# A change to a kernel

A Trainium2 kernel in raw Bass. Each change is traced through the code before it is run; then its result is given, and at the end why.

## The inputs

From the reference program:

~~~python
D_MODEL = 1024
BATCH = 1
SEQ = 256
DEPTH = 1
D_RNN = 1024
RNN_BLOCKS = 8
RNN_BLOCK_W = D_RNN // RNN_BLOCKS
CONV_W = 4
LRU_C = 8.0
N_HEADS = 8
HEAD_DIM = 128
D_ATTN = N_HEADS * HEAD_DIM
ROT_DIM = HEAD_DIM // 4
ROPE_THETA = 500000.0
DILATED_GROUPS = ((128, 1), (512, 4), (2048, 16))
NEG_INF = -1e30
IN_WIDTHS = (D_RNN, D_RNN, D_ATTN, D_ATTN, D_ATTN, D_ATTN, D_MODEL, D_MODEL)
D_IN = sum(IN_WIDTHS)
IN_SPLITS = [int(s) for s in np.cumsum(IN_WIDTHS)[:-1]]
NORM_EPS = 1e-6
DEPTH_2 = 2
PLE_DIM = 256
D_FF = 2816
EPS = 1e-6
ROPE_THETA_2 = 10000.0
RET_THETA = 10000.0
N_NORMS = 7
A_HEADS = 4
A_DK = 128
A_DV = 128
A_CHUNK = 64
B_Q_HEADS = 8
B_KV_HEADS = 2
B_HEAD_DIM = 64
B_WINDOW = 128
B_BLOCK = 128
C_HEADS = 4
C_DK = 256
C_DV = 512
C_CHUNK = 128
N_EVEN = (DEPTH_2 + 1) // 2
N_ODD = DEPTH_2 // 2
A_KW = A_HEADS * A_DK
A_VW = A_HEADS * A_DV
B_QW = B_Q_HEADS * B_HEAD_DIM
B_KW = B_KV_HEADS * B_HEAD_DIM
EVEN_IN = 2 * A_KW + 2 * A_VW + B_QW + 2 * B_KW
def setup_inputs(seed=0):
    out = dict(first_inputs(seed))
    for name, value in second_inputs(seed + 1).items():
        if name != "x":
            out[name + "_2"] = value
    return out
def setup_inputs(seed=0):
    import zlib
    import numpy as np
    out = dict(_drawn_inputs(seed))
    spreads = {}
    factors = {'g_norm': 8.0,
     'b_mod': 4.484,
     'b_gate': 27.388,
     'conv_b': 7.419,
     'b_a': 63.762,
     'b_x': 50.495,
     'hgrn_lb_2': 6.031}
    for name, (base, spread) in spreads.items():
        noise = np.random.default_rng([zlib.crc32(name.encode()), seed]).standard_normal(out[name].shape)
        drawn = base * np.exp(spread * noise) if base else spread * noise
        out[name] = __import__('jax').numpy.asarray(drawn.astype(out[name].dtype))
    for name, factor in factors.items():
        out[name] = (out[name] * factor).astype(out[name].dtype)
    return out
~~~

## The kernel

This version passes the check below. Parts that the changes do not touch are left out, as marked.

~~~python
import math
from contextlib import ExitStack
import numpy as np
import concourse.bass as bass
from concourse import mybir
from concourse.alu_op_type import AluOpType as ALU
F32 = mybir.dt.float32
F32R = mybir.dt.float32r
I32 = mybir.dt.int32
ACT = mybir.ActivationFunctionType
AX_X = mybir.AxisListType.X
P = 128
SEQ, D = 256, 1024
TOK = SEQ // P
KC = D // P
UNIT = 2048
RING = 4
BANK = 512
EPS = 1e-6
NEG = -1e30
HEADS, HD = 8, 128
ROT1 = HD // 4
CONV_W = 4
# ... lines 24 to 31 left out
B_HEADS, B_HD, B_KV = 8, 64, 2
C_HEADS, C_DK, C_DV = 4, 256, 512
FREQ1, FREQB, FREQC = ROT1 // 2, B_HD // 2, C_DK // 2
FREQS = FREQ1 + FREQB + FREQC
# ... lines 36 to 38 left out
N_MOD1, N_MOD2 = 8, 4
U_IN, U_OUT = 32, 12
U_GATE = 20
# ... lines 42 to 50 left out
SLOTS = 8 * 11
HEAD_SLOT = 38
CONV = ((11, 12, 13), (51, 52, 53))
GATE_R, GATE_I, DECAY, GATED = (17, 57), (20, 59), (20, 60), (21, 61)
# ... lines 55 to 63 stand in the diff
SWA_MIXES = (15, 17, 20, 22)
ODD_Q, ODD_K, ODD_G0, ODD_G1, ODD_V0, ODD_V1, ODD_O0, ODD_O1 = range(8)
# ... lines 66 to 69 left out
COL, _at = {}, 0
for _name, _n in (("c", 8), ("g_norm", 8), ("b_mod", 16), ("conv_w", 32), ("conv_b", 8), ("b_a", 8),
                  ("b_x", 8), ("lam", 8), ("lb", 8)):
    COL[_name] = _at
    _at += _n
N_COLS = _at
SETUP = N_COLS + 8 + FREQS + P
def build(nc, io):
    with ExitStack() as ctx:
        def sem(name):
            return ctx.enter_context(nc.semaphore(name))
        base = [(nc.sbuf_usable_end - nc.sbuf_bytes_remaining + 31) // 32 * 32]
        def placed(name, shape, dtype, at):
            return nc.alloc_sbuf_tensor_at(name, shape, dtype, offset=at)
        def sb(name, shape, dtype=F32):
            at = base[0]
# ... lines 86 to 88 left out
        raw = sb("raw", [P, RING, UNIT])
        whi = sb("whi", [P, RING, UNIT], F32R)
        wlo = sb("wlo", [P, RING, UNIT], F32R)
        mod_raw = placed("mod_raw", [P, N_MOD1, UNIT], F32, base[0] - 8 * RING * UNIT)
        h = sb("h", [P, TOK, D])
        xn = sb("xn", [P, TOK, D])
        feeds = sb("feeds", [P, 2, KC, SEQ], F32R)
        feed_hi, feed_lo = feeds[:, 0, :, :], feeds[:, 1, :, :]
# ... lines 97 to 99 left out
        bgate = placed("bgate", [P, 2 * D], F32, g_at)
        sin_t = sb("sin_t", [P, TOK, FREQS])
        cos_t = sb("cos_t", [P, TOK, FREQS])
        c_act = sb("c_act", [P, KC])
        mod = sb("mod", [P, 16])
        scale_g = sb("scale_g", [P, KC])
# ... lines 106 to 117 left out
        rs = sb("rs", [P, 4])
# ... lines 119 to 131 left out
        cols, ident = setup[:, 0:N_COLS], setup[:, N_COLS + 8:SETUP - FREQS]
# ... lines 133 to 146 left out
        base[0] = pool_at
# ... lines 148 to 152 left out
        ang = placed("ang", [P, TOK, FREQS], F32, qk_at)
        trn = placed("trn", [P, TOK, FREQS], F32, qk_at + 4 * TOK * FREQS)
        red = placed("red", [P, TOK, FREQS], F32, qk_at + 8 * TOK * FREQS)
        mod_more = placed("mod_more", [P, 2, UNIT], F32, base[0] - 4 * TOK * D)
# ... lines 157 to 167 stand in the diff
        ig = sb("ig", [P, 4, SEQ])
        rope1_a = placed("rope1_a", [P, HEADS, 2, FREQ1], F32, yat_at)
        rope1_b = placed("rope1_b", [P, HEADS, 2, FREQ1], F32, yat_at + 8 * HEADS * FREQ1)
# ... lines 171 to 176 stand in the diff
        gate_part = placed("gate_part", [P, D], F32, w_ax_at)
        pt1 = sb("pt1", [P, 3 * P])
        bias1 = sb("bias1", [P, 3 * P])
        not0 = sb("not0", [P, SEQ])
        is0 = sb("is0", [P, SEQ])
        ones = sb("ones", [P, P])
        base[0] = pool_at
# ... lines 184 to 193 left out
        base[0] = pool_at
        base[0] = pool_at + 4 * TOK * D
# ... lines 196 to 225 left out
        base[0] = pool_at
# ... lines 227 to 235 left out
        acc = [ctx.enter_context(nc.psum_tensor(f"acc{t}", [P, 2 * BANK], F32)) for t in range(TOK)]
        turn = ctx.enter_context(nc.psum_tensor("turn", [P, 2, BANK], F32))
        aux = ctx.enter_context(nc.psum_tensor("aux", [P, 2, BANK], F32))
        setup_loaded = sem("setup_loaded")
        x_loaded = [sem(f"x_loaded{t}") for t in range(TOK)]
        block1_loaded = sem("block1_loaded")
        loaded = [sem(f"loaded{i}") for i in range(RING)]
# ... lines 243 to 246 left out
        hi_ready = sem("hi_ready")
        lo_ready = sem("lo_ready")
        unit_used = sem("unit_used")
# ... lines 250 to 261 stand in the diff
        turned = [sem(f"turned{i}") for i in range(2)]
        moved = [sem(f"moved{i}") for i in range(2)]
        fed_hi = sem("fed_hi")
# ... lines 265 to 271 left out
        c_ready, first_fed = sem("c_ready"), sem("first_fed")
# ... lines 273 to 302 left out
        def lanes(t):
# ... lines 304 to 321 stand in the diff
            return [ap[:, P * i:P * i + P] for i in range(n)]
# ... lines 323 to 325 left out
        def _(act):
            n = {"u": 0, "e": [0, 0], "first": 0, "used": 0, "tb": 0, "ss": 0, "h": 0, "ple": 0, "mix": 0, "pre": 0,
                 "scaled": 0, "made": 0}
            def hi(times=1, it=None):
                for _ in range(times):
                    u = n["u"]
                    n["u"] += 1
                    if u >= U_TOTAL:
# ... lines 334 to 343 stand in the diff
                n["e"][t] += 1
                if t == 0:
                    n["first"] += 1
                    act.wait_ge(first_sums, n["first"] if it is None else it + n["first"])
                else:
                    n["used"] += units
                    act.wait_ge(unit_used, n["used"] if it is None else it * RING + n["used"])
# ... lines 351 to 362 left out
            def next_turn(it=None):
                b, k = n["tb"] % 2, n["tb"] // 2
                n["tb"] += 1
                act.wait_ge(turned[b], (0 if it is None else it) + (k + 1))
                return b
            def feed(dst, t, parts=2):
                for i in range(parts):
                    b = next_turn()
                    act.activation(dst[:, 4 * i:4 * i + 4, lanes(t)],
                                   turn[:, b, :].rearrange("p (c s) -> p c s", c=4), ACT.Copy).then_inc(fed_hi, 1)
# ... lines 373 to 375 left out
            def load_gains(dst, src, signal):
                act.dma_start(dst[:, :], src.partition_broadcast(P)).then_inc(signal, 16)
# ... lines 378 to 409 stand in the diff
                    act.activation(xn[:, t, :], acc[t][:, :], ACT.Copy).then_inc(acc_free[t], 1)
                elif g == G_V:
                    sums(t)
                    act.activation(v1[:, t, :], acc[t][:, :], ACT.Copy).then_inc(acc_free[t], 1)
                elif g in (G_XZ0, G_XZ1):
                    sums(t)
                    act.activation(xn[:, t, 0:BANK], acc[t][:, 0:BANK], ACT.Copy).then_inc(staged_act, 1)
# ... lines 417 to 420 left out
                elif g in (G_GR, G_GA):
                    sums(t)
                    act.wait_ge(acc_free[t], n["e"][t])
                    dst = sgr if g == G_GR else sga
# ... lines 425 to 461 left out
            def gates(half, which):
# ... lines 463 to 473 left out
                if which == 1:
# ... lines 475 to 478 left out
                    for c in range(4):
                        act.activation(xr[:, c, CONV_W - 1:], rg[:, c, :], ACT.Tanh,
                                       scale=sp8[:, 4 * half + c:4 * half + c + 1]).then_inc(tanh_done, 1)
            def decays(half):
                act.wait_ge(tanh_done, 4 * half + 4)
                for c in range(4):
                    act.activation(rg[:, c, :], rg[:, c, :], ACT.Exp,
                                   scale=nsp8[:, 4 * half + c:4 * half + c + 1]).then_inc(
# ... lines 487 to 498 left out
            for s in range(SLOTS + 1):
                g, j = s // 8, s % 8
                if s == SLOTS:
                    hi()
                if s == HEAD_SLOT + 2 * (HEADS - 1):
# ... lines 504 to 516 stand in the diff
                    feed(feed_hi, 0)
                if j in (5, 6, 7) or (j == 0 and 0 < s < SLOTS and g != G_GA + 1):
                    hi()
# ... lines 520 to 839 left out
            def odd():
# ... lines 841 to 866 left out
                for s in range(8 * ODD_O1 + 2):
# ... lines 868 to 883 left out
                    if s in ODD_TURNS:
                        n["tb"] += 1
                        b = next_turn()
                        act.activation((qcT if s < 15 else kcT)[:, 4:8, lanes(ODD_TURNS[s])],
                                       turn[:, b, :].rearrange("p (c s) -> p c s", c=4), ACT.Copy)\
                            .then_inc(moved[b], 1)
# ... lines 890 to 897 left out
            embedding(1)
# ... lines 899 to 926 stand in the diff
                sp.dma_start(raw[:, j, :], io["units"][N_MOD1 + U_GATE + j]).then_inc(loaded[j], 16)
            for j in range(RING):
                wait_gate_used(sp, j)
                sp.dma_start(raw[:, j, :], io["units"][raw_of(U_GATE) + j]).then_inc(loaded[j], 16)
            with sp.Fori(0, U_TOTAL // RING - U_GATE // RING - 1) as it:
                for j in range(RING):
                    wait_rest(sp, U_GATE + j, it)
                    sp.dma_start(raw[:, j, :], io["units"][bass.ds(it * RING + (raw_of(U_GATE) + RING + j), 1)][0])\
                        .then_inc(loaded[j], 16)
            for u in range(U_TOTAL // RING * RING, U_TOTAL):
                wait_rest(sp, u - RING)
                sp.dma_start(raw[:, u % RING, :], io["units"][raw_of(u)]).then_inc(loaded[u % RING], 16)
            stages = 1 + 2 * 4
            for t in range(TOK):
                for half in range(2):
                    part = slice(BANK * half, BANK * half + BANK)
# ... lines 943 to 946 left out
        def _(pool):
# ... lines 948 to 980 left out
            def rstd_heads(i, heads, width):
                n["ssm"] += 1
                pool.wait_ge(sqm_ready, n["ssm"])
                step(pool.tensor_scalar(msm[:, i, 0:heads], ssm[:, i, 0:heads], 1.0 / width, EPS,
                                        ALU.mult, ALU.add))
                pool.tensor_tensor(rsm[:, i, 0:heads], msm[:, i, 0:heads], mhalf[:, 0:heads], ALU.pow)\
                    .then_inc(rstdm_ready, 1)
            step(pool.memset(mhalf[:, :], -0.5))
# ... lines 989 to 994 stand in the diff
            for layer in range(2):
                norms()
                if layer == 0:
                    pool.wait_ge(even_loaded, 16 * 5)
                    for t in range(TOK):
                        pool.wait_ge(silu_ready, t + 1)
                        pool.tensor_tensor(sga2[:, t, :, :], sga2[:, t, :, :],
                                           onorm_a[:, :].rearrange("p (o d) -> p o d", o=1)
                                           .to_broadcast([P, A_HEADS, P]), ALU.mult).then_inc(gated, 1)
                    for t in range(TOK):
                        rstd_heads(t, A_HEADS, P)
                else:
                    pool.wait_ge(odd_loaded, 16 * 2)
                    for pair in range(2):
                        for t in range(TOK):
                            pool.wait_ge(acc_free[t], gates_at[TOK * pair + t])
                            part = sgc[:, t, 2 * pair:2 * pair + 2, :]
# ... lines 1012 to 1023 left out
        def _(dve):
# ... lines 1025 to 1027 left out
            def mark(ins):
                n["step"] += 1
                ins.then_inc(dve_step, 1)
            def settle():
                dve.wait_ge(dve_step, n["step"])
            def lo(times=1, it=None):
                for _ in range(times):
                    u = n["u"]
                    n["u"] += 1
                    if u >= U_TOTAL:
                        return
                    dve.wait_ge(hi_ready, u + 1 if it is None else it * RING + (u + 1))
                    dve.tensor_tensor(wlo[:, u % RING, :], raw[:, u % RING, :],
                                      whi[:, u % RING, :].bitcast(F32), ALU.subtract).then_inc(lo_ready, 1)
# ... lines 1042 to 1052 left out
            def next_turn(it=None):
                b, k = n["tb"] % 2, n["tb"] // 2
                n["tb"] += 1
                dve.wait_ge(turned[b], k + 1 if it is None else it + (k + 1))
                return b
# ... lines 1058 to 1071 left out
            def next_rstd():
                i = n["rs"] % 4
                n["rs"] += 1
                dve.wait_ge(rstd_ready, n["rs"])
                return rs[:, i:i + 1]
# ... lines 1077 to 1090 left out
            def add_out(t, out, next_norm):
                r = next_rstd()
                for half in range(2):
                    ins = dve.scalar_tensor_tensor(h[:, t, halves[half]], out[:, halves[half]], r, h[:, t, halves[half]],
# ... lines 1095 to 1106 left out
            def rotate(t, heads, half, table, a, b, width):
# ... lines 1108 to 1116 left out
                dve.tensor_tensor(x, a[:, :, :, :], b[:, :, :, :], ALU.add).then_inc(staged_dve, 1)
            dve.wait_ge(setup_loaded, 16)
            lam = cols[:, COL["lam"]:COL["lam"] + KC]
            mark(dve.tensor_scalar(tiny[:, 0, :], lam, -1.0, None, ALU.mult))
            settle()
# ... lines 1122 to 1194 stand in the diff
                for t in range(TOK):
                    mark(dve.tensor_scalar(ang[:, t, ROPE1], invf[:, ROPE1], pos_f[:, t:t + 1], None, ALU.mult))
                    mark(dve.tensor_scalar(ang[:, t, FREQ1:], invf[:, FREQ1:], pos_f[:, TOK + t:TOK + t + 1], None,
                                           ALU.mult))
                settle()
            def reduced(table, shift):
                two_pi, parts = 2 * math.pi, []
                rest = two_pi
                for _ in range(3):
                    scale = 2.0 ** (7 - math.floor(math.log2(rest)))
                    parts.append(math.floor(rest * scale) / scale)
                    rest -= parts[-1]
                parts.append(rest)
                big = 1.5 * 2.0 ** 23
                mark(dve.tensor_scalar(trn[:, :, :], ang[:, :, :], 1.0 / two_pi, shift, ALU.mult, ALU.add))
                settle()
                mark(dve.tensor_scalar(trn[:, :, :], trn[:, :, :], big, big, ALU.add, ALU.subtract))
                settle()
                src = ang
                for part in parts:
                    mark(dve.scalar_tensor_tensor(red[:, :, :], trn[:, :, :], -part, src[:, :, :], ALU.mult, ALU.add))
                    settle()
                    src = red
                if shift:
                    mark(dve.tensor_scalar(red[:, :, :], red[:, :, :], math.pi / 2, None, ALU.add))
# ... lines 1220 to 1225 stand in the diff
                mark(dve.tensor_scalar(z, e, 2.0, None, ALU.add))
# ... lines 1227 to 1250 left out
                dve.wait_ge(block1_loaded, 16 * 4)
                mark(dve.tensor_copy(not0[:, :], pos_row[:, :]))
                settle()
# ... lines 1254 to 1261 stand in the diff
                n["pre"] += 1
# ... lines 1263 to 1271 left out
            def block1_sums(g, t):
# ... lines 1273 to 1278 left out
                elif g in (G_GR, G_GA):
                    sums(t)
                    dve.wait_ge(scores_ready, HEADS)
                    dst, at = (sgr, 0) if g == G_GR else (sga, D)
# ... lines 1283 to 1326 left out
            def conv(half, tap):
                dve.wait_ge(conv_begun, 4 * half + 4)
                for c in range(4):
                    f = COL["conv_w"] + 8 * tap + 4 * half + c
                    ins = dve.scalar_tensor_tensor(xc[:, c, :], xr[:, c, tap:tap + SEQ], cols[:, f:f + 1],
# ... lines 1332 to 1631 left out
            def even():
# ... lines 1633 to 1777 left out
                for t in range(TOK):
                    dve.wait_ge(rstdm_ready, t + 1)
                    for a in range(A_HEADS):
                        ins = dve.scalar_tensor_tensor(ymix[:, t, P * a:P * a + P], aux[:, t, P * a:P * a + P],
# ... lines 1782 to 1801 left out
            def odd():
# ... lines 1803 to 1812 left out
                def gate_out(k):
# ... lines 1814 to 1816 left out
                    for e in range(2):
                        y = sgc[:, t, 2 * pair + e, :]
                        ins = dve.scalar_tensor_tensor(y, aux[:, e, :], rsm[:, k, e:e + 1], y, ALU.mult, ALU.mult)
# ... lines 1820 to 1860 left out
        def _(pe):
# ... lines 1862 to 1870 left out
            def rounded(out, xh, xl, wh, first):
                pe.matmul(out, xh, wh, start=first, stop=False)
                pe.matmul(out, xl, wh, start=False, stop=False)
            def wide(u, i, t, it=None):
                s, out = u % RING, acc[t][:, BANK * (i // 2):BANK * (i // 2) + BANK]
                for k in range(4):
                    c, w = 4 * (i % 2) + k, slice(BANK * k, BANK * k + BANK)
                    rounded(out, feed_hi[:, c, lanes(t)], feed_lo[:, c, lanes(t)], whi[:, s, w], c == 0)
                rest(u, t, it)
                for k in range(4):
                    c, w = 4 * (i % 2) + k, slice(BANK * k, BANK * k + BANK)
                    last = pe.matmul(out, feed_hi[:, c, lanes(t)], wlo[:, s, w], start=False, stop=c == KC - 1)
                return last
# ... lines 1884 to 1906 left out
            def unit(u, t, it=None):
                if t == 0:
                    pe.wait_ge(hi_ready, u + 1 if it is None else it * RING + (u + 1))
# ... lines 1910 to 1912 left out
            def ends(ins, t, last):
                if t == 1:
                    ins.then_inc(unit_used, 1)
                elif last:
                    ins.then_inc(first_sums, 1)
            def turns(parts, it=None):
                b, k = n["tb"] % 2, n["tb"] // 2
                n["tb"] += 1
                if k:
                    pe.wait_ge(moved[b], k if it is None else it + k)
                for i, part in enumerate(parts):
                    last = pe.transpose(turn[:, b, P * i:P * i + P], part, ident[:, :])
                last.then_inc(turned[b], 1)
# ... lines 1926 to 1954 left out
            def group_deep(count, xh, xl, chunk, first, last, hooks):
                u0 = n["u"]
                n["u"] += count
                for t in range(TOK):
                    if first:
                        ready(t)
                    for i in range(count):
                        if hooked(count, i, t) and hooks[t] is not None:
                            hooks[t]()
                        unit(u0 + i, t)
                        ins = deep(u0 + i, i, t, xh, xl, chunk + 2 * i, first and i == 0, last and i == count - 1)
# ... lines 1966 to 2024 stand in the diff
                    feed_rows(xn[:, t, :], staged_dve, "dve")
                    if g == G_K and t == 1:
                        keys_turned.append(n["tb"] // 2)
                elif g in (G_XZ0, G_XZ1):
                    n["act"] += 1
                    pe.wait_ge(staged_act, n["act"])
                    turns(chunks(xn[:, t, 0:BANK]))
                    pe.wait_ge(acc_free[t], g + 1)
                    turns(chunks(xn[:, t, BANK:D]))
                elif g == G_GA:
                    pe.wait_ge(mixed_read, HEADS)
                    feed_rows(yat[:, t, :])
                elif g == G_OR:
                    feed_rows(xn[:, t, :], staged_dve, "dve")
                elif g == G_WO:
                    feed_normed(xn[:, t, :])
# ... lines 2041 to 2070 left out
            def head_mix(i):
# ... lines 2072 to 2077 left out
                v = slice(HD * i, HD * i + HD)
                pe.matmul(aux[:, 0, 3 * P:], pt1[:, 0:P], v1[:, 0, v], start=True, stop=True)
# ... lines 2080 to 2096 stand in the diff
                    gates((GATE_R, GATE_I)[which].index(s), which)
                if k == 1 and 1 <= a <= HEADS:
                    head_mix(a - 1)
                if s == GATEB_SLOT:
                    pe.wait_ge(mixed_read, HEADS)
                    wait_gate_used(pe, N_MOD2 - 1)
                    for b in range(2):
# ... lines 2104 to 2116 stand in the diff
                        pe.wait_ge(rnn_fed, t + 1)
                    elif g > G_GA:
# ... lines 2119 to 2124 left out
            def ffn(second, layer):
# ... lines 2126 to 2131 left out
                def turned_rounded(u, half, c):
                    s = u % RING
                    for b in range(2):
                        both = acc[c][:, BANK * b:BANK * b + BANK]
                        for k in range(4):
                            kc, at = 4 * half + k, BANK * k + SEQ * b + P * c
                            pe.matmul(both, whi[:, s, at:at + P], feeds[:, :, kc, :], start=kc == 0, stop=False)
                def turned_rest(u, half, c):
                    s = u % RING
                    for b in range(2):
                        for k in range(4):
                            kc, at = 4 * half + k, BANK * k + SEQ * b + P * c
# ... lines 2144 to 2457 left out
def constants():
# ... lines 2459 to 2467 left out
    bias1 = np.where(count > 0, np.log(np.maximum(count, 1)), NEG)
# ... lines 2469 to 2479 left out
    return {"ident": np.eye(P, dtype=f32), "bias1": tiles(bias1), "bias_b": tiles(bias_b),
            "mask_a": np.ascontiguousarray(mask_a, f32), "reset_a": reset,
            "decay": np.ascontiguousarray(decay, f32), "invf": invf.astype(f32)}
def kernel(**inputs):
# ... lines 2484 to 2488 left out
    w_in = a["w_in"][0].reshape(D, 8, D)
    x_r, z_r, q, k, v, z_a, g_r, g_a = (w_in[:, i] for i in range(8))
    half = [slice(0, BANK), slice(BANK, D)]
    first = [x_r[:, half[0]], z_r[:, half[0]], q, k, v, z_a]
# ... lines 2493 to 2499 stand in the diff
    units += [deep_units(w) for w in (a["w_out_attn"][0], a["w_out_rnn"][0], a["w_o"][0])]
    kw = A_HEADS * P
    swa_q = even_in[:, 4 * kw:5 * kw].reshape(D, B_KV, B_HEADS // B_KV, B_HD).transpose(0, 2, 1, 3).reshape(D, kw)
    even_kv = even_in[:, 5 * kw:].reshape(KC, P, 256).transpose(1, 0, 2).reshape(1, P, UNIT)
# ... lines 2504 to 2518 left out
    units = np.concatenate(units)
# ... lines 2520 to 2543 left out
    io = {name: nc.dram_tensor(f"in_{name}", y.shape, mybir.dt.from_np(y.dtype), kind="ExternalInput").ap()
          for name, y in arrays.items()}
# ... lines 2546 to 2549 left out
~~~

## The check

Each version is built for the chip and then run in the instruction-level simulator with its race detector on. The run must end, and the outputs must be finite and agree with the reference within bounds. A version can fail by a data race, a semaphore race, a deadlock, NaN or inf, wrong values, a read of memory that it has not written, or a refusal by the build. The simulator fills memory that was never written with NaN and refuses most reads of bytes that still belong to an earlier tile.

## Change 1, to the kernel above

~~~diff
--- before.py
+++ after.py
@@ -55,9 +55,10 @@
 RECURRENCE, KEPT, MULT, SCAN = (25, 61), (25, 65), (27, 67), (28, 67)
 TABLES_SLOT, PARAMETERS_SLOT, COLUMNS_SLOT = 10, 12, 18
 MOD2_SLOT, MOD2_UNITS, GATEB_SLOT = 30, (33, 34, 35, 36), 74
-FIRST_ORDER = ((0, 0), (0, 1), (1, 0), (1, 1), (2, 0), (3, 0), (2, 1), (3, 1))
-MOD_PE = ((0, 2), (0,))
-MOD_DVE = ((1, 3, 4, 5, 6, 7), (1, 2, 3, 4, 5, 6, 7))
+FIRST_PARTS = KC // 2
+MOD_PE = (0, 1, 6)
+REST_POOL = (1, 3)
+FIRST_TURNS_SLOT = 8
 EVEN_TURNS = ("q0 k0 q1 k1 f0 g0 p0 p4 p1 p5 f1 g1 p2 p6 p3 p7 s0 s1 h0 h1").split()
 SWA_SCORES = (11, 13, 15, 17)
 SWA_TURNS = (14, 16, 19, 21)
@@ -157,11 +158,12 @@
         v1 = sb("v1", [P, TOK, D])
         yat_at = base[0]
         yat = sb("yat", [P, TOK, D])
-        mod_part = placed("mod_part", [P, 2 * D], F32, yat_at)
+        c_row = placed("c_row", [P, D], F32, yat_at)
         sz_at = base[0]
         sz = sb("sz", [P, KC, SEQ])
         full = placed("full", [P, KC, SEQ], F32, sz_at)
         xr = sb("xr", [P, 4, CONV_W - 1 + SEQ])
+        xc_at = base[0]
         xc = sb("xc", [P, 4, SEQ])
         rg = sb("rg", [P, 4, SEQ])
         ig_at = base[0]
@@ -171,6 +173,8 @@
         gate_b = placed("gate_b", [P, D], F32, ig_at)
         w_ax_at = base[0]
         w_ax = sb("w_ax", [P, 2, 2, 4, P])
+        mod_late = [placed("mod_late0", [P, UNIT], F32, xc_at), placed("mod_late1", [P, UNIT], F32, w_ax_at)]
+        mod_junk = [placed("mod_junk0", [P, D], F32, yat_at + 4 * D), placed("mod_junk1", [P, D], F32, ig_at)]
         s1_at = base[0]
         s1 = sb("s1", [P, 2, 3 * P])
         pos_row = placed("pos_row", [P, SEQ], I32, s1_at)
@@ -250,12 +254,10 @@
         mod_used = sem("mod_used")
         mod_loaded = [sem(f"mod_loaded{r}") for r in range(N_MOD1)]
         mod_columns = sem("mod_columns")
-        shift_part, scale_part = sem("shift_part"), sem("scale_part")
-        columns_read = sem("columns_read")
-        mod_summed = sem("mod_summed")
+        row_spread, row_copied = sem("row_spread"), sem("row_copied")
         mod_done = sem("mod_done")
         x_staged = [sem(f"x_staged{t}") for t in range(TOK)]
-        first_full = sem("first_full")
+        x_turned, chunk_made = sem("x_turned"), sem("chunk_made")
         first_sums = sem("first_sums")
         mix_ready = sem("mix_ready")
         acc_free = [sem(f"acc_free{t}") for t in range(TOK)]
@@ -304,18 +306,17 @@
             return slice(P * t, P * t + P)
         def wait_rest(engine, u, it=None):
             engine.wait_ge(lo_ready, u + 1 if it is None else it * RING + (u + 1))
-        def mod_source(half, r):
-            pair, part = r // 2, slice(D * (r % 2), D * (r % 2) + D)
-            if half == 0:
-                return mod_raw[:, pair, part]
-            return mod_raw[:, RING + 2 + pair, part] if pair < 2 else mod_more[:, pair - 2, part]
-        def by_kind(ap, half):
-            return ap.rearrange("p (s f) -> p s f", s=2)[:, :, 4 * half:4 * half + 4]
-        def mod_count(half, r):
-            return half * len(MOD_DVE[0]) + MOD_DVE[half].index(r) + 1
-        MODS_USED = len(MOD_DVE[0]) + len(MOD_DVE[1])
+        def mod_home(j):
+            homes = [mod_raw[:, k, :] for k in (2, 3, RING + 2, RING + 3)]
+            homes += [mod_more[:, 0, :], mod_more[:, 1, :], mod_late[0][:, :], mod_late[1][:, :]]
+            return homes[j]
+        def mod_column_out(j):
+            return acc[j][:, BANK:BANK + 1] if j < 2 else turn[:, 0, j:j + 1]
+        def first_rows_out(c):
+            bank = turn if c < KC // 2 else aux
+            return bank[:, c // 2 % 2, SEQ * (c % 2):SEQ * (c % 2) + SEQ]
         def wait_gate_used(engine, r):
-            engine.wait_ge(mod_used, MODS_USED + r + 1)
+            engine.wait_ge(mod_used, r + 1)
         def by_two(ap):
             return ap.rearrange("p (i n) -> p i n", i=2)
         def chunks(ap, n=4):
@@ -334,10 +335,9 @@
                         return
                     more = 0 if it is None else it
                     act.wait_ge(loaded[u % RING], more * 16 + 16 * (loads_of(u) // RING + 1))
-                    if u < RING:
-                        act.wait_ge(mod_columns, min(u + 1, 2))
-                        act.wait_ge(mod_used, mod_count(0, 2 * u + 1))
-                    else:
+                    if 2 <= u < RING:
+                        act.wait_ge(mod_done, u - 1)
+                    if u >= RING:
                         act.wait_ge(unit_used, more * RING + (u - RING + 1))
                     act.activation(whi[:, u % RING, :], raw[:, u % RING, :], ACT.Copy).then_inc(hi_ready, 1)
             def sums(t, units=RING, it=None):
@@ -378,32 +378,33 @@
             def first_rows():
                 act.wait_ge(rstd_ready, 1)
                 act.activation(xn[:, 0, :], h[:, 0, :], ACT.Copy, scale=rs[:, 0:1]).then_inc(x_staged[0], 1)
-            def first_feed(half, t):
-                b = next_turn()
-                act.wait_ge(mod_done, half + 1)
-                for c in range(4):
-                    f = 4 * half + c
-                    act.activation(full[:, f, lanes(t)], turn[:, b, P * c:P * c + P], ACT.Identity,
-                                   bias=mod[:, f:f + 1], scale=scale_g[:, f:f + 1])\
-                        .then_inc(moved[b] if c == 3 else first_full, 1)
-                act.wait_ge(first_full, 3 * (2 * half + t + 1))
-                act.wait_ge(moved[b], half + 1)
-                part = (slice(None), slice(4 * half, 4 * half + 4), lanes(t))
-                act.activation(feed_hi[part], full[part], ACT.Copy).then_inc(fed_hi, 1)
+            def first_feed(c):
+                act.wait_ge(mod_done, c + 1)
+                act.wait_ge(x_turned, c // 2 + 1)
+                for dst in (full, feed_hi):
+                    ins = act.activation(dst[:, c, :], first_rows_out(c), ACT.Identity,
+                                         bias=mod[:, c:c + 1], scale=scale_g[:, c:c + 1])
+                ins.then_inc(chunk_made, 1)
             act.wait_ge(setup_loaded, 16)
             act.activation(c_act[:, :], cols[:, COL["c"]:COL["c"] + KC], ACT.Silu).then_inc(c_ready, 1)
             act.wait_ge(x_loaded[0], 16)
             square_sum(h[:, 0, :], xn[:, 0, :])
-            first_rows()
             act.wait_ge(x_loaded[1], 16)
             square_sum(h[:, 1, :], xn[:, 1, :])
+            act.wait_ge(row_spread, 1)
+            act.activation(c_row[:, :], acc[1][:, :], ACT.Copy).then_inc(row_copied, 1)
+            first_rows()
             hi()
-            first_feed(0, 0)
-            first_feed(0, 1)
-            hi(2)
-            first_feed(1, 0)
+            first_feed(0)
+            first_feed(1)
             hi()
-            first_feed(1, 1)
+            first_feed(2)
+            first_feed(3)
+            hi()
+            first_feed(4)
+            hi()
+            for c in (5, 6, 7):
+                first_feed(c)
             def block1_sums(g, t):
                 if g in (G_Q, G_K):
                     sums(t)
@@ -504,13 +505,15 @@
                     head_exp(HEADS - 1)
                 if s == 8 * (G_GA + 1):
                     hi()
-                if j == 0 and s:
+                if j == 0 and s > 8:
                     block1_sums(g - 1, 1)
                 if s == SLOTS:
                     after_h()
                     pre_square(0, v1[:, 0, :])
                 if j == (4 if g else 6):
                     block1_sums(g, 0)
+                if s == 7:
+                    block1_sums(0, 1)
                 if j == 7 and g < G_WO:
                     block1_turned(g, 0)
                 if s == SLOTS - 1:
@@ -899,28 +902,27 @@
         @block.sync
         def _(sp):
             sp.dma_start(setup[:, :], io["setup"]).then_inc(setup_loaded, 16)
-            for pair in (0, 1):
-                sp.dma_start(mod_raw[:, pair, :], io["units"][pair]).then_inc(mod_loaded[pair], 16)
-            sp.dma_start(h[:, 0, :], io["x"][lanes(0), :]).then_inc(x_loaded[0], 16)
-            for pair in (2, 3):
-                sp.dma_start(mod_raw[:, pair, :], io["units"][pair]).then_inc(mod_loaded[pair], 16)
-            sp.dma_start(h[:, 1, :], io["x"][lanes(1), :]).then_inc(x_loaded[1], 16)
-            sp.dma_start(raw[:, 0, :], io["units"][N_MOD1]).then_inc(loaded[0], 16)
-            sp.dma_start(mod_raw[:, RING + 2, :], io["units"][4]).then_inc(mod_loaded[4], 16)
-            sp.dma_start(raw[:, 1, :], io["units"][N_MOD1 + 1]).then_inc(loaded[1], 16)
-            sp.dma_start(mod_raw[:, RING + 3, :], io["units"][5]).then_inc(mod_loaded[5], 16)
-            for pair in (2, 3):
-                sp.dma_start(mod_more[:, pair - 2, :], io["units"][4 + pair]).then_inc(mod_loaded[4 + pair], 16)
-            for j in (2, 3):
-                sp.dma_start(raw[:, j, :], io["units"][N_MOD1 + j]).then_inc(loaded[j], 16)
-            sp.dma_start(w_ax[:, :, :, :, :], io["w_ax"]).then_inc(block1_loaded, 16)
-            sp.dma_start(bias1[:, :], io["bias1"]).then_inc(block1_loaded, 16)
-            sp.dma_start(bgate[:, :], io["b_gate"].partition_broadcast(P)).then_inc(block1_loaded, 16)
-            sp.dma_start(pos_row[:, :], io["pos_row"].partition_broadcast(P)).then_inc(block1_loaded, 16)
-            with sp.Fori(0, U_GATE // RING - 1) as it:
+            for t in range(TOK):
+                sp.dma_start(h[:, t, :], io["x"][lanes(t), :]).then_inc(x_loaded[t], 16)
+            for kind, i in (("mod", 0), ("unit", 0), ("mod", 1), ("unit", 1), ("mod", 2), ("mod", 3), ("mod", 4),
+                            ("unit", 2), ("mod", 5), ("unit", 3), ("mod", 6), ("mod", 7)):
+                if kind == "mod":
+                    sp.dma_start(mod_home(i), io["units"][i]).then_inc(mod_loaded[i], 16)
+                else:
+                    sp.dma_start(raw[:, i, :], io["units"][N_MOD1 + i]).then_inc(loaded[i], 16)
+            for j in range(RING):
+                wait_rest(sp, j)
+                sp.dma_start(raw[:, j, :], io["units"][N_MOD1 + RING + j]).then_inc(loaded[j], 16)
+                if j == 1:
+                    sp.wait_ge(mod_done, KC)
+                    sp.dma_start(w_ax[:, :, :, :, :], io["w_ax"]).then_inc(block1_loaded, 16)
+                    sp.dma_start(bias1[:, :], io["bias1"]).then_inc(block1_loaded, 16)
+                    sp.dma_start(bgate[:, :], io["b_gate"].partition_broadcast(P)).then_inc(block1_loaded, 16)
+                    sp.dma_start(pos_row[:, :], io["pos_row"].partition_broadcast(P)).then_inc(block1_loaded, 16)
+            with sp.Fori(0, U_GATE // RING - 2) as it:
                 for j in range(RING):
-                    wait_rest(sp, j, it)
-                    sp.dma_start(raw[:, j, :], io["units"][bass.ds(it * RING + (N_MOD1 + RING + j), 1)][0])\
+                    wait_rest(sp, RING + j, it)
+                    sp.dma_start(raw[:, j, :], io["units"][bass.ds(it * RING + (N_MOD1 + 2 * RING + j), 1)][0])\
                         .then_inc(loaded[j], 16)
             for j in range(N_MOD2):
                 wait_rest(sp, U_GATE - RING + j)
@@ -989,6 +991,13 @@
             pool.memset(ones[:, :], 1.0)
             pool.memset(xr[:, :, 0:CONV_W - 1], 0.0).then_inc(pads_ready, 1)
             rstd(2)
+            for u in REST_POOL:
+                pool.wait_ge(hi_ready, u + 1)
+                pool.wait_ge(lo_ready, u)
+                if u >= 2:
+                    pool.wait_ge(mod_done, FIRST_PARTS)
+                pool.tensor_tensor(wlo[:, u, :], raw[:, u, :], whi[:, u, :].bitcast(F32), ALU.subtract)\
+                    .then_inc(lo_ready, 1)
             rstd(2)
             for t in range(TOK):
                 rstd_pre(t)
@@ -1122,73 +1131,6 @@
             dve.tensor_tensor(tiny[:, 1, :], tiny[:, 0, :], lam, ALU.max).then_inc(lam_abs, 1)
             dve.tensor_tensor(tiny[:, 9, 0:A_HEADS], cols[:, COL["lb"]:COL["lb"] + A_HEADS],
                               cols[:, COL["lb"] + A_HEADS:COL["lb"] + 2 * A_HEADS], ALU.subtract).then_inc(lam_abs, 1)
-            n["rs"] += 1
-            def mod_products(half, rows):
-                dst, kinds = mod_part[:, D * half:D * half + D], ((0, BANK), (BANK, D))
-                for r in rows:
-                    dve.wait_ge(mod_loaded[4 * half + r // 2], 16)
-                    src, c = mod_source(half, r), c_act[:, r:r + 1]
-                    if r == MOD_DVE[half][0]:
-                        dve.tensor_scalar(dst, src, c, None, ALU.mult).then_inc(mod_used, 1)
-                    elif r < KC - 1:
-                        dve.scalar_tensor_tensor(dst, src, c, dst, ALU.mult, ALU.add).then_inc(mod_used, 1)
-                    else:
-                        for (a, b), signal in zip(kinds, (shift_part, mod_used)):
-                            dve.scalar_tensor_tensor(dst[:, a:b], src[:, a:b], c, dst[:, a:b], ALU.mult, ALU.add)\
-                                .then_inc(signal, 1)
-                    if r < KC - 1:
-                        dve.wait_ge(mod_used, mod_count(half, r))
-            def mod_begun(half):
-                seen = len(MOD_PE[0]) * half
-                dve.wait_ge(mod_columns, seen + len(MOD_PE[half]))
-                before = by_kind(cols[:, COL["b_mod"]:COL["b_mod"] + 2 * KC], half)
-                for i in range(len(MOD_PE[half])):
-                    at = 2 * KC * half + KC * i
-                    ins = dve.tensor_tensor(by_kind(mod[:, :], half),
-                                            aux[:, 0, at:at + KC].rearrange("p (s f) -> p s f", s=2), before, ALU.add)
-                    before = by_kind(mod[:, :], half)
-                    if i < len(MOD_PE[half]) - 1:
-                        mark(ins)
-                        settle()
-                    else:
-                        ins.then_inc(columns_read, 1)
-                dve.wait_ge(columns_read, half + 1)
-            def mod_ended(half):
-                dve.wait_ge(mod_summed, half + 1)
-                mark(dve.tensor_tensor(by_kind(mod[:, :], half),
-                                       aux[:, 1, KC * half:KC * half + KC].rearrange("p (s f) -> p s f", s=2),
-                                       by_kind(mod[:, :], half), ALU.add))
-                settle()
-                part = slice(4 * half, 4 * half + 4)
-                dve.scalar_tensor_tensor(scale_g[:, part], mod[:, KC + 4 * half:KC + 4 * half + 4], 1.0,
-                                         cols[:, COL["g_norm"] + 4 * half:COL["g_norm"] + 4 * half + 4],
-                                         ALU.add, ALU.mult).then_inc(mod_done, 1)
-            def first_rest(half, t):
-                n["tb"] += 1
-                n["fed"] += 1
-                dve.wait_ge(fed_hi, n["fed"])
-                part = (slice(None), slice(4 * half, 4 * half + 4), lanes(t))
-                dve.tensor_tensor(feed_lo[part], full[part], feed_hi[part].bitcast(F32), ALU.subtract)\
-                    .then_inc(first_fed, 1)
-            dve.wait_ge(c_ready, 1)
-            mod_products(0, MOD_DVE[0])
-            mod_begun(0)
-            r = next_rstd()
-            dve.tensor_scalar(xn[:, 1, :], h[:, 1, :], r, None, ALU.mult).then_inc(x_staged[1], 1)
-            mod_ended(0)
-            lo()
-            first_rest(0, 0)
-            mod_products(1, MOD_DVE[1][0:1])
-            first_rest(0, 1)
-            mod_products(1, MOD_DVE[1][1:])
-            mod_begun(1)
-            lo()
-            mod_ended(1)
-            dve.wait_ge(mod_used, MODS_USED)
-            lo()
-            first_rest(1, 0)
-            lo()
-            first_rest(1, 1)
             def angles():
                 mark(dve.tensor_copy(pos_f[:, :], pos_i[:, 0:4]))
                 settle()
@@ -1220,6 +1162,53 @@
                     settle()
                 dve.tensor_scalar(table[:, :, :], red[:, :, :], 3.1415925, -3.1415925, ALU.min, ALU.max)\
                     .then_inc(angles_ready, 1)
+            def first_scales(j):
+                src = mod_home(j)
+                dve.wait_ge(mod_loaded[j], 16)
+                for kind in range(2):
+                    f = KC * kind + j
+                    before = cols[:, COL["b_mod"] + f:COL["b_mod"] + f + 1]
+                    if kind and j in MOD_PE:
+                        dve.wait_ge(mod_columns, MOD_PE.index(j) + 1)
+                        mark(dve.tensor_tensor(mod[:, f:f + 1], mod_column_out(j), before, ALU.add))
+                    else:
+                        mark(dve.tensor_tensor_reduce(mod_junk[kind][:, :], src[:, D * kind:D * kind + D], c_row[:, :], 1.0,
+                                                      before, ALU.mult, ALU.add, mod[:, f:f + 1]))
+                settle()
+                dve.scalar_tensor_tensor(scale_g[:, j:j + 1], mod[:, KC + j:KC + j + 1], 1.0,
+                                         cols[:, COL["g_norm"] + j:COL["g_norm"] + j + 1], ALU.add, ALU.mult)\
+                    .then_inc(mod_done, 1)
+            def first_rest(c):
+                dve.wait_ge(chunk_made, c + 1)
+                dve.tensor_tensor(feed_lo[:, c, :], full[:, c, :], feed_hi[:, c, :].bitcast(F32), ALU.subtract)\
+                    .then_inc(first_fed, 1)
+            angles()
+            reduced(sin_t, 0.0)
+            n["rs"] += 1
+            r = next_rstd()
+            dve.tensor_scalar(xn[:, 1, :], h[:, 1, :], r, None, ALU.mult).then_inc(x_staged[1], 1)
+            dve.wait_ge(row_copied, 1)
+            first_scales(0)
+            lo()
+            first_rest(0)
+            first_scales(1)
+            n["u"] += 1
+            first_rest(1)
+            first_scales(2)
+            first_scales(3)
+            first_rest(2)
+            first_rest(3)
+            first_scales(4)
+            first_rest(4)
+            dve.wait_ge(lo_ready, 2)
+            lo()
+            n["u"] += 1
+            first_scales(5)
+            first_scales(6)
+            first_rest(5)
+            first_scales(7)
+            first_rest(6)
+            first_rest(7)
             def small_columns():
                 dve.wait_ge(lam_exp, 1)
                 e, z, z2, q = (tiny[:, k, :] for k in (2, 5, 6, 7))
@@ -1254,8 +1243,6 @@
                 mark(dve.tensor_scalar(is0[:, :], not0[:, :], 0.0, None, ALU.is_equal))
                 settle()
                 dve.tensor_scalar(not0[:, :], not0[:, :], 0.0, None, ALU.not_equal).then_inc(rows_copied, 1)
-            angles()
-            reduced(sin_t, 0.0)
             z_moved, gates_moved = [], []
             block1_rs = []
             def block1_gains():
@@ -1966,59 +1953,83 @@
                         ends(ins, t, last and i == count - 1)
                     if t == 0 and hooks[2] is not None:
                         hooks[2]()
-            def mod_column(half, i):
-                r = MOD_PE[half][i]
-                pe.wait_ge(mod_loaded[4 * half + r // 2], 16)
-                for f in range(KC):
-                    at = 2 * KC * half + KC * i + f
-                    last = pe.matmul(aux[:, 0, at:at + 1], mod_source(half, r)[:, P * f:P * f + P], c_act[:, r:r + 1],
+            def spread_row():
+                pe.wait_ge(c_ready, 1)
+                for r in range(KC):
+                    last = pe.matmul(acc[1][:, P * r:P * r + P], c_act[:, r:r + 1].to_broadcast([P, P]), ident[:, :],
                                      start=True, stop=True)
+                last.then_inc(row_spread, 1)
+            def mod_column(j):
+                if j == MOD_PE[0]:
+                    pe.wait_ge(row_copied, 1)
+                pe.wait_ge(mod_loaded[j], 16)
+                for r in range(KC):
+                    last = pe.matmul(mod_column_out(j), mod_home(j)[:, D + P * r:D + P * r + P], c_act[:, r:r + 1],
+                                     start=(r == 0), stop=(r == KC - 1))
                 last.then_inc(mod_columns, 1)
-            def mod_sums(half):
-                pe.wait_ge(shift_part, half + 1)
-                for f in range(KC):
-                    if f == KC // 2:
-                        pe.wait_ge(mod_used, mod_count(half, KC - 1))
-                    at = KC * half + f
-                    last = pe.matmul(aux[:, 1, at:at + 1], mod_part[:, D * half + P * f:D * half + P * f + P],
-                                     ones[:, 0:1], start=True, stop=True)
-                last.then_inc(mod_summed, 1)
-            def first_turns(half, t):
-                pe.wait_ge(x_staged[t], 1)
-                turns(chunks(xn[:, t, BANK * half:BANK * half + BANK]))
-            def wide_part(u, i, t, rest):
-                s = u % RING
-                for k in range(4):
-                    c = 4 * (i % 2) + k
-                    w, out = slice(BANK * k, BANK * k + BANK), acc[t][:, BANK * (i // 2):BANK * (i // 2) + BANK]
-                    if rest:
-                        last = pe.matmul(out, feed_hi[:, c, lanes(t)], wlo[:, s, w], start=False, stop=False)
-                    else:
-                        pe.matmul(out, feed_hi[:, c, lanes(t)], whi[:, s, w], start=(c == 0), stop=False)
-                        last = pe.matmul(out, feed_lo[:, c, lanes(t)], whi[:, s, w], start=False, stop=False)
-                return last
+            def first_turns(pair):
+                for t in range(TOK):
+                    if pair == 0:
+                        pe.wait_ge(x_staged[t], 1)
+                    for c in (2 * pair, 2 * pair + 1):
+                        last = pe.transpose(first_rows_out(c)[:, lanes(t)], xn[:, t, P * c:P * c + P], ident[:, :])
+                last.then_inc(x_turned, 1)
+            def first_part(u, c, t, rest):
+                s, k = u % RING, c % FIRST_PARTS
+                w, out = slice(BANK * k, BANK * k + BANK), acc[t][:, BANK * (u % 2):BANK * (u % 2) + BANK]
+                if rest:
+                    return pe.matmul(out, feed_hi[:, c, lanes(t)], wlo[:, s, w], start=False, stop=(c == KC - 1))
+                rounded(out, feed_hi[:, c, lanes(t)], feed_lo[:, c, lanes(t)], whi[:, s, w], c == 0)
+            def first_chunks(units, chunks_):
+                for c in chunks_:
+                    pe.wait_ge(first_fed, c + 1)
+                    for u in units:
+                        pe.wait_ge(hi_ready, u + 1)
+                        for t in range(TOK):
+                            first_part(u, c, t, False)
+            def first_rests(units, chunks_):
+                for u in units:
+                    pe.wait_ge(lo_ready, u + 1)
+                    for c in chunks_:
+                        for t in range(TOK):
+                            last = first_part(u, c, t, True)
+                    if c % FIRST_PARTS == FIRST_PARTS - 1:
+                        last.then_inc(unit_used, 1)
             pe.wait_ge(pads_ready, 1)
-            pe.wait_ge(c_ready, 1)
-            mod_column(0, 0)
-            mod_column(0, 1)
-            first_turns(0, 0)
-            mod_sums(0)
-            first_turns(0, 1)
-            pe.wait_ge(columns_read, 1)
-            mod_column(1, 0)
+            spread_row()
+            mod_column(0)
+            first_turns(0)
+            mod_column(1)
+            for pair in (1, 2, 3):
+                first_turns(pair)
+            first_chunks((0,), (0,))
+            first_chunks((0,), (1,))
+            first_rests((0,), (0, 1))
+            first_chunks((0,), (2,))
+            first_chunks((1,), (0, 1, 2))
+            first_rests((0,), (2,))
+            first_rests((1,), (0, 1, 2))
+            first_chunks((0, 1), (3,))
+            first_rests((0, 1), (3,))
+            first_chunks((2,), (4,))
+            mod_column(6)
+            first_rests((2,), (4,))
+            first_chunks((2, 3), (5,))
+            first_chunks((3,), (4,))
+            first_rests((2, 3), (5,))
+            first_rests((3,), (4,))
+            first_chunks((2, 3), (6,))
+            first_rests((2, 3), (6,))
+            pe.wait_ge(first_fed, KC)
             for t in range(TOK):
-                pe.wait_ge(first_fed, t + 1)
-                unit(0, t)
-                ends(wide(0, 0, t), t, False)
-            for t in range(TOK):
-                first_turns(1, t)
-            pe.wait_ge(hi_ready, 2)
-            wide_part(1, 2, 0, False)
-            mod_sums(1)
-            wide_part(1, 2, 1, False)
-            pe.wait_ge(lo_ready, 2)
-            for t in range(TOK):
-                ends(wide_part(1, 2, t, True), t, False)
+                for u in (2, 3):
+                    first_part(u, KC - 1, t, False)
+                for u in (2, 3):
+                    last = first_part(u, KC - 1, t, True)
+                    if t:
+                        last.then_inc(unit_used, 1)
+                if t == 0:
+                    last.then_inc(first_sums, 1)
             keys_turned = []
             def block1_turns(g, t):
                 if g in (G_Q, G_K):
@@ -2080,17 +2091,19 @@
                 pe.matmul(aux[:, 1, 3 * P:], pt1[:, P:2 * P], v1[:, 0, v], start=True, stop=False)
                 pe.matmul(aux[:, 1, 3 * P:], pt1[:, 2 * P:], v1[:, 1, v], start=False, stop=True).then_inc(mixed, 1)
             n["e"] = [1, 1]
-            for s in range(4, SLOTS):
+            for s in range(8, SLOTS):
                 g, t, i = s // 8, s // 4 % 2, s % 4
                 a, k = (s - HEAD_SLOT) // 2, (s - HEAD_SLOT) % 2
                 if k == 0 and 0 <= a < HEADS:
                     head_scores(a)
                 if k == 0 and 1 <= a <= HEADS:
                     head_turns(a - 1)
+                if s == FIRST_TURNS_SLOT:
+                    block1_turns(0, 0)
                 if i == 3:
                     if t == 1:
                         block1_turns(g, 0)
-                    elif g:
+                    else:
                         block1_turns(g - 1, 1)
                 if s in GATE_R or s in GATE_I:
                     which = 0 if s in GATE_R else 1
@@ -2104,13 +2117,6 @@
                         last = pe.matmul(aux[:, b, :], ones[:, :], gate_part[:, BANK * b:BANK * b + BANK],
                                          start=True, stop=True)
                     last.then_inc(gateb_ready, 1)
-                if g == 0:
-                    u, t = FIRST_ORDER[s]
-                    if u == 2:
-                        pe.wait_ge(first_fed, TOK + t + 1)
-                    unit(u, t)
-                    ends(wide(u, 2 * (u % 2) + 1, t), t, u == 3)
-                    continue
                 if i == 0:
                     ready(t)
                     if g == G_OR:
@@ -2493,7 +2499,10 @@
     second = [x_r[:, half[1]], z_r[:, half[1]], g_r, g_a]
     w_mod = a["w_mod"][0]
     even_in = a["even_w_in_2"][0]
-    mods = w_mod[:, 0:2 * D].reshape(4, 2, P, 2, 2, BANK).transpose(4, 0, 2, 1, 3, 5).reshape(N_MOD1, P, UNIT)
+    shifts, scales = (w_mod[:, D * i:D * i + D].T.reshape(KC, P, D) for i in range(2))
+    scales = [w_mod[:, D + P * j:D + P * j + P].reshape(KC, P, P).transpose(1, 0, 2).reshape(P, D) if j in MOD_PE
+              else scales[j] for j in range(KC)]
+    mods = np.concatenate([shifts, np.stack(scales)], axis=2)
     opening = wide_units(np.concatenate(first[0:2], axis=1))[[0, 2, 1, 3]]
     units = [mods, opening] + [wide_units(w) for w in first[2:]]
     units += [deep_units(w_mod[:, 2 * D:])] + [wide_units(w) for w in second]
~~~

### Trace

1. The diff, hunk by hunk.
- Constants: `FIRST_ORDER`, `MOD_DVE` go; `MOD_PE = (0, 1, 6)`, `REST_POOL = (1, 3)`, `FIRST_TURNS_SLOT = 8` come.
- Placements: `c_row`, `mod_late`, `mod_junk` on yat, xc/rg, w_ax, ig.
- Semaphores: `row_spread`, `row_copied`, `x_turned`, `chunk_made` come; five go.
- Helpers: `mod_home`, `mod_column_out`, `first_rows_out`; `wait_gate_used` loses `MODS_USED`.
- ACT: waits in `hi`, `first_feed(c)`, opening order, `block1_sums(0, 1)` at slot 7.
- SP: load order, a second explicit round, `Fori` one trip shorter.
- Pool: units 1 and 3 of `wlo`, signalling `lo_ready`.
- DVE: new mod sums and rests; `angles()` and `reduced(sin_t, 0.0)` move earlier.
- PE: opening rewritten, slots start at 8. Host: `mods` relaid.

2. Do the mod homes collide with weights? `mod_raw` starts 8·4·2048 = 65536 bytes before the end of wlo, so indices 0..3 are whi and 4..7 are wlo. Homes 0..3 are whi[2], whi[3], wlo[2], wlo[3]. `hi` for u=2 waits `mod_done` 1, for u=3 it waits 2; PE's columns 0 and 1 precede those through `mod_columns`. DVE's `lo` on u=2 follows `first_scales(2)` and its settle. Pool's u=3 waits `mod_done` 4. All four close.

3. Late homes: `mod_late0` is 8192 bytes from `xc_at`, exactly xc plus rg (4096 each). `mod_late1` is 8192 bytes, exactly w_ax (2·2·4·128·4). SP loads w_ax only after `sp.wait_ge(mod_done, KC)`. `c_row` and `mod_junk0` are the two 4096-byte halves of yat; `mod_junk1` is ig's 4096. Each junk write is followed by `settle()` before the next j. No overlap.

4. Do the early angles meet `mod_more`? `ang`, `trn`, `red` take 3·2·176·4 = 4224 bytes from `qk_at`; `mod_more` begins 8192 bytes before v1. The lines that define `qk_at` are left out. The printed lines show no overlap, and the name suggests more than one 8192-byte tensor there. This stays a residual risk, since the loads of mod 4 and 5 wait for nothing.

5. Values. `spread_row` gives out[m, n] = c_act[n, r], so `c_row[128r+n]` is c at 128r+n. Shifts and ordinary scales hold w_mod transposed, [j, p, d], so the free-axis sum is column 128j+p. The PE form holds [k, 128r+m] = w[128r+k, D+128j+m], summed over r with start at r=0. Both agree, and b_mod is the seed or is added.

6. PSUM banks. `row_copied` is awaited before `mod_column(0)` writes acc[0] bank 1; column 1 goes to acc[1] bank 1, also after the copy. Unit 0 uses bank 0. Unit 1 opens bank 1 only after `first_chunks((0,), (2,))` has waited `first_fed` 3, hence after DVE's `first_scales(0)` and `(1)` read those columns. `mod_column(6)` writes turn bank 0 after `first_fed` 5, when ACT has read chunks 0 and 1 there; ACT is then on aux. The first `turns` comes after `first_fed` 8, past DVE's read of column 6. The Trainium skill warns of collisions per bank and quadrant; these semaphores keep the engines apart.

7. Accumulation. Units 0,1 cover c 0..3 and units 2,3 cover c 4..7, with bank u % 2, matching `[[0, 2, 1, 3]]`. Start is only at c=0 and on the first hi product of each bank and token; stop is at c=7. The Trainium skill says a start clears the bits of the whole bank, and each bank has one start. Chunk 5 of unit 3 before chunk 4 is only a different order of sums.

8. Counts. `unit_used`: units 0 and 1 signal at c=3, two; the tail's t=1 signals units 2 and 3, total 4. `first_sums` gets one. ACT's `sums(1)` waits 4. SP: explicit round u 4..7, then U_GATE // RING − 2 = 3 trips give u 8..19, the last index 2·4 + N_MOD1 + 8 + 3 = u 19. The old `turns` and their `moved`, `fed_hi`, `n["tb"]`, `n["fed"]` counts leave PE, ACT and DVE together, so the parities restart at 0 everywhere.

9. Cycles? DVE `first_rest(0)` needs `chunk_made` 1, from `mod_done` 1 and `x_turned` 1. ACT's second `hi` follows `first_feed(1)`, needing `mod_done` 2, which DVE gives after `first_rest(0)`. DVE's wait for `lo_ready` 2 needs Pool u=1, which needs `hi_ready` 2 and `lo_ready` 1, both earlier. `first_scales(6)` needs PE's column 6, after `first_fed` 5 and `hi_ready` 3; DVE has given rest 4 by then. SP's `mod_done` 8 needs no reload. Nothing waits in a ring.

10. `lo_ready` now has two engines signalling. Order: DVE 1; Pool waits `lo_ready` 1, gives 2; DVE waits 2, gives 3; Pool waits 3, gives 4. Does DVE's fifth (u=4) follow Pool's fourth? DVE's own wait is `hi_ready` 5, which ACT gives at slot 5 after `loaded[0]` and `unit_used` 1. `unit_used` 1 comes from unit 0 at c=3 and does not imply Pool's unit 3. If DVE issued u=4 with nothing else in between, a wait for 4 could be met by the wrong increment. DVE's slot loop is left out. Its `sums(0)` would supply the order, since `first_sums` comes after PE's `lo_ready` 4. The printed lines neither place `lo` before that nor after, so this stays open.

11. ACT's `first_feed` signals only its second write. The Trainium skill states ScalarE is strict FIFO. The two writes go to different buffers, `full` and `feed_hi`, on one queue.

12. Slots on PE: `block1_turns(0, 0)` at 8, `(0, 1)` at 11 through the bare `else`. ACT's `block1_turned(0, 0)` at slot 7 waits for PE's slot 8, whose turns need ACT's `staged_act` and `acc_free`, both before it. The move of `block1_sums(0, 1)` to slot 7 keeps ACT's order t=0 then t=1.

13. Weighing. Layout, bank use, counts and dependency order all close on printed lines. The riskiest new access is the shared `lo_ready`: its first four increments are chained by waits, and the fifth depends on lines left out, with a semaphore race as the likeliest failure. The rest is consistent, so a pass is forecast with moderate confidence.

Verdict before the run: it passes the check (chance of passing: 62 in 100).

### Result

The version failed with a semaphore race.

~~~text
SemaphoreRace: DVE (I-2185) increments semaphore 115:lo_ready from 4 to 5 and is not ordered after PE (I-4244)'s wait for it >= 4, which can be met by Pool (I-1925) (incremented it to 4) and also by this update: on hardware the wait may pass after either.
~~~

## Trying a fix

Step 10 found this fault: DVE's increment of `lo_ready` from 4 to 5 (I-2185) is ordered neither after the wait for 4 of PE (I-4244) nor after Pool's increment to 4 (I-1925). A DVE wait for 4 before its next `lo()` supplies that order.

~~~diff
--- before.py
+++ after.py
@@ -1210,4 +1210,5 @@
             first_rest(6)
             first_rest(7)
+            dve.wait_ge(lo_ready, RING)
             def small_columns():
                 dve.wait_ge(lam_exp, 1)
~~~

The fifth increment now follows all four earlier ones, which also covers the waits of SP. Pool's fourth needs `hi_ready` 4, `lo_ready` 3 and `mod_done` 4, all given without DVE passing the new line, so no ring of waits arises. No count or space changes. What remains is a second fault hidden in the slots or in the homes on `mod_more`. Chance of passing: 77 in 100.

The patched version passed the check.

The run confirms that the new wait closes the race and that no deadlock or second fault shows in the check; the patched version was not run on a chip. The patch cures the fault and keeps the whole change. It gives up a possible overlap: DVE's work after `first_rest(7)` now waits for Pool's unit 3. The place of DVE's next `lo()` is in lines left out; by the rule, a wait for 4 directly before it would do as well.

## Why change 1 failed

The rule that decides the case: an increment that a wait did not count, but that could also meet it in place of one that it counted, is safe only when it is ordered after that wait, or after the increments that the wait counted. `hi_ready` 5, the only wait of DVE's next `lo()`, gives neither, since the path to it goes through `unit_used` 1.

By the code a chip could be harmed (not run): PE could read `wlo[:, 3, :]` before Pool has written it, and SP's `wait_rest(sp, j)` with j = 3 could reload `raw[:, 3, :]` while Pool reads it.

In the kernel before change 1 DVE alone produced `lo_ready`, in order.

The trace in hindsight. Step 10 reached the exact place and asked the right question: "Does DVE's fifth (u=4) follow Pool's fourth?" It then supposed that DVE's `sums(0)`, a line not printed there, "would supply the order", and left the point open. So the first sentence on the fix says too much: step 10 raised the fault as a possibility, and the run found it. The run shows that this order was missing. Step 13 had gone on to forecast a pass.

The printed lines already pointed that way. ACT calls `hi()` for unit 4 at slot 5 (`if j in (5, 6, 7)`), while its `block1_sums(g, 0)` for group 0 stands at slot 6. `hi_ready` 5 can therefore rise before ACT waits for `first_sums`. After `n["u"] += 1` for unit 3 no printed DVE line of the failing version waits for `lo_ready` 4; the patched version adds that wait.

Step 13's statement that counts and dependency order "all close on printed lines" contradicts step 10. The recounts in steps 4 and 8 hold: 4224 bytes, three `Fori` trips, units 8 to 19.

To carry over. When a change splits one counting semaphore between two engines, check the hand-over in both directions, above all the first increment after the split ends: it must be ordered after the other engine's last count, or after every wait that this count is meant to meet. A direct wait for that count is one way; another chain of waits will do as well.
